# Spacing of the background steps that broadcast the per-token RMS factor in phase 1

A Trainium2 kernel in Tile, reviewed for correctness before it was run.

## The reference

~~~python
import jax, jax.numpy as jnp
from jax import lax
import numpy as np
D_MODEL = 1024
BATCH = 1
SEQ = 2048
DEPTH = 1
GRID_W = 64
MEM_TOKENS = 256
MLSTM_HEADS = 4
MLSTM_QK_DIM = 64
MLSTM_V_DIM = 128
MLSTM_CHUNK = 64
MLSTM_CONV = 5
NA_HEADS = 8
NA_HEAD_DIM = 32
NA_WIN_ROWS = 8
NA_WIN_COLS = 16
MEM_HEADS = 4
MEM_HEAD_DIM = 64
N_BRANCH = 3
D_FF = 4 * D_MODEL
EPS = 1e-6
MLSTM_QK_W = MLSTM_HEADS * MLSTM_QK_DIM
MLSTM_V_W = MLSTM_HEADS * MLSTM_V_DIM
NA_W = NA_HEADS * NA_HEAD_DIM
MEM_W = MEM_HEADS * MEM_HEAD_DIM
IN_SPLITS = (2 * MLSTM_QK_W, MLSTM_V_W, MLSTM_V_W, 2 * MLSTM_HEADS, 2 * MLSTM_HEADS,
             3 * NA_W, MEM_W, N_BRANCH * D_MODEL)
D_IN = sum(IN_SPLITS)
kernel_name = 'hybrid_mlstm_natten_memxattn_block'
def rmsnorm(x, g):
    xf = x.astype(jnp.float32)
    y = xf * lax.rsqrt(jnp.mean(xf * xf, axis=-1, keepdims=True) + EPS)
    return (y * g.astype(jnp.float32)).astype(x.dtype)
def short_conv(x, w, b):
    c = x.shape[-1]
    y = lax.conv_general_dilated(
        x, w[:, None, :].astype(x.dtype), window_strides=(1,),
        padding=[(MLSTM_CONV // 2, MLSTM_CONV // 2)],
        dimension_numbers=('NWC', 'WIO', 'NWC'), feature_group_count=c)
    return y + b.astype(x.dtype)
def _mlstm_chunk_step(carry, inp):
    c_st, n_st, m_st = carry
    q, k, v, ig, lf = inp
    L = q.shape[-2]
    tril = jnp.tril(jnp.ones((L, L), dtype=bool))
    b = jnp.cumsum(lf, axis=-1)
    d_log = jnp.where(tril, b[..., :, None] - b[..., None, :] + ig[..., None, :], -jnp.inf)
    inter = b + m_st[..., None]
    m_t = jnp.maximum(inter, jnp.max(d_log, axis=-1))
    s = jnp.einsum('bhtd,bhsd->bhts', q, k) * jnp.exp(d_log - m_t[..., None])
    w_inter = jnp.exp(inter - m_t)
    num = (jnp.einsum('bhts,bhsv->bhtv', s, v)
           + w_inter[..., None] * jnp.einsum('bhvd,bhtd->bhtv', c_st, q))
    den = jnp.sum(s, axis=-1) + w_inter * jnp.einsum('bhd,bhtd->bht', n_st, q)
    h = num / jnp.maximum(jnp.abs(den), jnp.exp(-m_t))[..., None]
    b_last = b[..., -1]
    w_log = b_last[..., None] - b + ig
    m_new = jnp.maximum(b_last + m_st, jnp.max(w_log, axis=-1))
    decay = jnp.exp(b_last + m_st - m_new)
    ws = jnp.exp(w_log - m_new[..., None])
    c_new = decay[..., None, None] * c_st + jnp.einsum('bhs,bhsv,bhsd->bhvd', ws, v, k)
    n_new = decay[..., None] * n_st + jnp.einsum('bhs,bhsd->bhd', ws, k)
    return (c_new, n_new, m_new), h
def mlstm_chunkwise(q, k, v, ig, lf):
    bsz, s, nh, dk = q.shape
    dv = v.shape[-1]
    nc = s // MLSTM_CHUNK
    def chunks(a):
        a = a.reshape((bsz, nc, MLSTM_CHUNK, nh) + a.shape[3:])
        return jnp.swapaxes(jnp.moveaxis(a, 1, 0), 2, 3)
    init = (jnp.zeros((bsz, nh, dv, dk), jnp.float32),
            jnp.zeros((bsz, nh, dk), jnp.float32),
            jnp.full((bsz, nh), -jnp.inf, jnp.float32))
    _, hs = lax.scan(_mlstm_chunk_step, init,
                     (chunks(q), chunks(k), chunks(v), chunks(ig), chunks(lf)))
    return jnp.swapaxes(jnp.moveaxis(hs, 0, 1), 2, 3).reshape(bsz, s, nh, dv)
def neighbourhood_attention(q, k, v, rpb):
    bsz, s, nh, dh = q.shape
    rows = s // GRID_W
    win_r = min(NA_WIN_ROWS, rows)
    grid = lambda a: a.reshape(bsz, rows, GRID_W, nh, dh)
    qg, kg, vg = grid(q), grid(k), grid(v)
    row_start = jnp.clip(jnp.arange(rows) - win_r // 2, 0, rows - win_r)
    cols = jnp.arange(GRID_W)
    col_idx = (jnp.clip(cols - NA_WIN_COLS // 2, 0, GRID_W - NA_WIN_COLS)[:, None]
               + jnp.arange(NA_WIN_COLS))
    col_off = col_idx - cols[:, None] + (NA_WIN_COLS - 1)
    def one_row(r):
        rs = row_start[r]
        q_row = lax.dynamic_index_in_dim(qg, r, axis=1, keepdims=False)
        k_win = lax.dynamic_slice_in_dim(kg, rs, win_r, axis=1)[:, :, col_idx]
        v_win = lax.dynamic_slice_in_dim(vg, rs, win_r, axis=1)[:, :, col_idx]
        row_off = rs + jnp.arange(win_r) - r + (NA_WIN_ROWS - 1)
        bias = rpb[:, row_off[None, :, None], col_off[:, None, :]]
        sc = (jnp.einsum('bchd,bicjhd->bhcij', q_row, k_win).astype(jnp.float32)
              + bias.astype(jnp.float32)[None])
        p = jax.nn.softmax(sc.reshape(bsz, nh, GRID_W, win_r * NA_WIN_COLS), axis=-1)
        p = p.reshape(sc.shape).astype(v.dtype)
        return jnp.einsum('bhcij,bicjhd->bchd', p, v_win)
    out = lax.map(one_row, jnp.arange(rows))
    return jnp.moveaxis(out, 0, 1).reshape(bsz, s, nh * dh)
def memory_cross_attention(q, mem_n, w_mem_kv, g_mem_q, g_mem_k):
    bsz, s, _ = q.shape
    m = mem_n.shape[1]
    k, v = jnp.split(mem_n @ w_mem_kv, 2, axis=-1)
    q = rmsnorm(q.reshape(bsz, s, MEM_HEADS, MEM_HEAD_DIM), g_mem_q) * (MEM_HEAD_DIM ** -0.5)
    k = rmsnorm(k.reshape(bsz, m, MEM_HEADS, MEM_HEAD_DIM), g_mem_k)
    v = v.reshape(bsz, m, MEM_HEADS, MEM_HEAD_DIM)
    sc = jnp.einsum('bshd,bmhd->bhsm', q, k).astype(jnp.float32)
    p = jax.nn.softmax(sc, axis=-1).astype(v.dtype)
    return jnp.einsum('bhsm,bmhd->bshd', p, v).reshape(bsz, s, MEM_W)
def hybrid_layer(x, mem, g_mix, w_in, conv_w, conv_b, b_igate, b_fgate, g_mlstm, w_proj_mlstm,
                 g_na_q, g_na_k, rpb, w_proj_na, g_mem, w_mem_kv, g_mem_q, g_mem_k,
                 w_proj_mem, w_out, g_ffn, w_up, w_down):
    bsz, s, _ = x.shape
    h = rmsnorm(x, g_mix)
    z = h @ w_in
    split_idx = np.cumsum(np.array(IN_SPLITS))[:-1]
    qk_m, v_m, o_m, i_pre, f_pre, qkv_na, q_mem, gate_pre = jnp.split(z, split_idx, axis=-1)
    qk_m = jax.nn.silu(short_conv(qk_m, conv_w, conv_b))
    q_m, k_m = jnp.split(qk_m, 2, axis=-1)
    q_m = q_m.reshape(bsz, s, MLSTM_HEADS, MLSTM_QK_DIM).astype(jnp.float32) * (MLSTM_QK_DIM ** -0.5)
    k_m = k_m.reshape(bsz, s, MLSTM_HEADS, MLSTM_QK_DIM).astype(jnp.float32)
    vv = v_m.reshape(bsz, s, MLSTM_HEADS, MLSTM_V_DIM).astype(jnp.float32)
    i_log = i_pre.reshape(bsz, s, 2, MLSTM_HEADS).astype(jnp.float32) + b_igate.astype(jnp.float32)
    f_log = jax.nn.log_sigmoid(f_pre.reshape(bsz, s, 2, MLSTM_HEADS).astype(jnp.float32)
                               + b_fgate.astype(jnp.float32))
    flip = lambda a: jnp.flip(a, axis=1)
    h_fwd = mlstm_chunkwise(q_m, k_m, vv, i_log[:, :, 0], f_log[:, :, 0])
    h_bwd = flip(mlstm_chunkwise(flip(q_m), flip(k_m), flip(vv),
                                 flip(i_log[:, :, 1]), flip(f_log[:, :, 1])))
    h_m = rmsnorm(h_fwd + h_bwd, g_mlstm.reshape(MLSTM_HEADS, MLSTM_V_DIM))
    h_m = (h_m.reshape(bsz, s, MLSTM_V_W) * jax.nn.sigmoid(o_m.astype(jnp.float32))).astype(x.dtype)
    q_na, k_na, v_na = jnp.split(qkv_na.reshape(bsz, s, 3, NA_HEADS, NA_HEAD_DIM), 3, axis=2)
    q_na = rmsnorm(q_na[:, :, 0], g_na_q) * (NA_HEAD_DIM ** -0.5)
    k_na = rmsnorm(k_na[:, :, 0], g_na_k)
    h_na = neighbourhood_attention(q_na, k_na, v_na[:, :, 0], rpb)
    h_mem = memory_cross_attention(q_mem, rmsnorm(mem, g_mem), w_mem_kv, g_mem_q, g_mem_k)
    gates = jax.nn.sigmoid(gate_pre).reshape(bsz, s, N_BRANCH, D_MODEL)
    y = (gates[:, :, 0] * (h_m @ w_proj_mlstm)
         + gates[:, :, 1] * (h_na @ w_proj_na)
         + gates[:, :, 2] * (h_mem @ w_proj_mem))
    x = x + y @ w_out
    u = rmsnorm(x, g_ffn) @ w_up
    return x + jnp.square(jax.nn.relu(u)) @ w_down
def setup_inputs(seed: int = 0) -> dict:
    key = jax.random.key(seed)
    ks = jax.random.split(key, 24)
    nrm = lambda k, shape, scale: jax.random.normal(k, shape, jnp.float32) * scale
    gain = lambda k, shape: 1.0 + 0.1 * jax.random.normal(k, shape, jnp.float32)
    L = DEPTH
    f_bias = (jnp.linspace(3.0, 6.0, MLSTM_HEADS, dtype=jnp.float32)[None, None, :]
              + nrm(ks[8], (L, 2, MLSTM_HEADS), 0.1))
    return {
        'x': nrm(ks[0], (BATCH, SEQ, D_MODEL), 1.0),
        'mem': nrm(ks[1], (BATCH, MEM_TOKENS, D_MODEL), 1.0),
        'g_mix': gain(ks[2], (L, D_MODEL)),
        'w_in': nrm(ks[3], (L, D_MODEL, D_IN), D_MODEL ** -0.5),
        'conv_w': nrm(ks[4], (L, MLSTM_CONV, 2 * MLSTM_QK_W), MLSTM_CONV ** -0.5),
        'conv_b': nrm(ks[5], (L, 2 * MLSTM_QK_W), 0.02),
        'b_igate': nrm(ks[6], (L, 2, MLSTM_HEADS), 0.1),
        'b_fgate': f_bias,
        'g_mlstm': gain(ks[7], (L, MLSTM_V_W)),
        'w_proj_mlstm': nrm(ks[9], (L, MLSTM_V_W, D_MODEL), MLSTM_V_W ** -0.5),
        'g_na_q': gain(ks[10], (L, NA_HEAD_DIM)),
        'g_na_k': gain(ks[11], (L, NA_HEAD_DIM)),
        'rpb': nrm(ks[12], (L, NA_HEADS, 2 * NA_WIN_ROWS - 1, 2 * NA_WIN_COLS - 1), 0.1),
        'w_proj_na': nrm(ks[13], (L, NA_W, D_MODEL), NA_W ** -0.5),
        'g_mem': gain(ks[14], (L, D_MODEL)),
        'w_mem_kv': nrm(ks[15], (L, D_MODEL, 2 * MEM_W), D_MODEL ** -0.5),
        'g_mem_q': gain(ks[16], (L, MEM_HEAD_DIM)),
        'g_mem_k': gain(ks[17], (L, MEM_HEAD_DIM)),
        'w_proj_mem': nrm(ks[18], (L, MEM_W, D_MODEL), MEM_W ** -0.5),
        'w_out': nrm(ks[19], (L, D_MODEL, D_MODEL), D_MODEL ** -0.5),
        'g_ffn': gain(ks[20], (L, D_MODEL)),
        'w_up': nrm(ks[21], (L, D_MODEL, D_FF), D_MODEL ** -0.5),
        'w_down': nrm(ks[22], (L, D_FF, D_MODEL), D_FF ** -0.5),
    }
def reference(x, mem, g_mix, w_in, conv_w, conv_b, b_igate, b_fgate, g_mlstm, w_proj_mlstm,
              g_na_q, g_na_k, rpb, w_proj_na, g_mem, w_mem_kv, g_mem_q, g_mem_k,
              w_proj_mem, w_out, g_ffn, w_up, w_down):
    for l in range(DEPTH):
        x = hybrid_layer(x, mem, g_mix[l], w_in[l], conv_w[l], conv_b[l], b_igate[l], b_fgate[l],
                         g_mlstm[l], w_proj_mlstm[l], g_na_q[l], g_na_k[l], rpb[l], w_proj_na[l],
                         g_mem[l], w_mem_kv[l], g_mem_q[l], g_mem_k[l], w_proj_mem[l], w_out[l],
                         g_ffn[l], w_up[l], w_down[l])
    return x
_drawn_inputs = setup_inputs
def setup_inputs(seed=0):
    import zlib
    import numpy as np
    out = dict(_drawn_inputs(seed))
    spreads = {}
    factors = {'conv_b': 32.004,
     'b_igate': 64.0,
     'g_na_q': 6.629,
     'g_na_k': 6.582,
     'rpb': 28.737,
     'g_mem': 6.754,
     'g_mem_q': 8.0,
     'g_mem_k': 8.0,
     'g_mlstm': 7.255}
    for name, (base, spread) in spreads.items():
        noise = np.random.default_rng([zlib.crc32(name.encode()), seed]).standard_normal(out[name].shape)
        drawn = base * np.exp(spread * noise) if base else spread * noise
        out[name] = __import__('jax').numpy.asarray(drawn.astype(out[name].dtype))
    for name, factor in factors.items():
        out[name] = (out[name] * factor).astype(out[name].dtype)
    return out
~~~

## The kernel before

This version passed the check below.

Parts that the change does not touch are left out, as marked.

~~~python
import contextlib
import functools
import numpy as np
import concourse.bass as bass
from concourse import mybir
F32 = mybir.dt.float32
F32R = mybir.dt.float32r
BF16 = mybir.dt.bfloat16
AF = mybir.ActivationFunctionType
ALU = mybir.AluOpType
AX = mybir.AxisListType
PSUM = bass.MemoryType.PSUM
DRAM = bass.MemoryType.DRAM
D = 1024
S = 2048
TB = 512
LOW, LATER, LATER_A, SOON = 100, 60, 60, 40
START_2, ROWS_2 = 20, 8
ALONE = 6
CUT = 384
PAD = 256
EV = {1: 2, 2: 2, 3: 8}
XT = 2
PREP_V = 2
RMS_0, MEM_LOAD = 2, 2
NA_LATER, NA_VALUES = 5, 3
NAB = 4
LATER_3 = 4
STORE = 'sync'
WSP, WRAW, AHEAD = 5, 3, 5
NB = S // TB
SCRATCH = 1024
EPS = 1e-6
NEG = -1e30
FF = 4096
ROWS, GW = 32, 64
GATES_1, GATES_2 = [2, 3], [1, 0]
SPILL = [0, 1]
NA_RATE = {0: 1, 1: 1, 2: 1, 3: 2}
# ... lines 40 to 62 left out
class Body:
# ... lines 64 to 72 left out
    def t(self, tag, shape, bufs, dt=F32):
        self.n += 1
        return self.p_a.tile(list(shape), dt, name=f"{tag}_{self.n}", tag=tag, bufs=bufs)
# ... lines 76 to 79 left out
    def ps(self, tag, shape=(128, 512)):
        self.n += 1
        return self.p_ps.tile(list(shape), F32, name=f"{tag}_{self.n}", tag=tag, padded_shape=[128, 512] if len(shape) == 2 else None)
# ... lines 83 to 123 left out
    def fetch(self, parts=1):
# ... lines 125 to 131 left out
        raw = self.p_w.tile([128, 1056], F32, name=f"wr_{self.n}", tag="wraw", bufs=WRAW)
        w = self.p_ws.tile([128, 2112], F32R, name=f"ws_{self.n}", tag="wsp", bufs=WSP)
# ... lines 134 to 151 left out
    def fetch_sums(self, i0, i1):
        nc = self.nc
        raw, ops = [], {}
        for i in (i0, i1):
            self.n += 1
            r = self.p_w.tile([128, 1056], F32, name=f"wr_{self.n}", tag="wraw", bufs=WRAW)[:, :1024]
# ... lines 158 to 160 left out
        for names in (("a11", "s2"), ("s1", "s3"), ("a12", "a22"), ("s4",)):
            self.n += 1
            w = self.p_ws.tile([128, 2112], F32R, name=f"ws_{self.n}", tag="wsp", bufs=WSP)
# ... lines 164 to 197 left out
    def run(self):
        tc = self.tc
        with tc.tile_pool(name="ws", bufs=1) as self.p_ws, \
             tc.tile_pool(name="h", bufs=1) as self.p_h, \
             tc.tile_pool(name="w", bufs=1) as self.p_w, \
             tc.tile_pool(name="c", bufs=1) as self.p_c, \
             tc.tile_pool(name="dr", bufs=1, space=DRAM) as self.p_d:
# ... lines 205 to 207 left out
    def pad(self, pool, n):
        self.n += 1
        self.nc.vector.memset(pool.tile([128, n // 4], F32, name=f"pad_{self.n}"), 0.0)
    def psum(self, fn, **bufs):
        with self.tc.tile_pool(name="ps" + fn.__name__, bufs=1, space=PSUM) as pool:
            self.p_ps = PsPool(pool, bufs)
            fn()
    def phases(self):
# ... lines 216 to 218 left out
        with tc.tile_pool(name="x", bufs=1) as self.p_x, \
             tc.tile_pool(name="p1", bufs=1) as self.p_a:
            self.ev_bufs = EV[1]
            self.psum(self.phase_1, mm=2, tr=3, mx=3)
        with tc.tile_pool(name="b", bufs=1) as self.p_b:
            self.pad(self.p_b, PAD)
            with tc.tile_pool(name="p2", bufs=1) as self.p_a:
                self.ev_bufs = EV[2]
                self.psum(self.phase_2, mm=2, pn=2, mx=4)
            with tc.tile_pool(name="p3", bufs=1) as self.p_a:
                self.ev_bufs = EV[3]
                self.psum(self.phase_3, mm=8)
    def consts(self):
        nc, a = self.nc, self.a
        ct = lambda name, shape, dt=F32: self.p_c.tile(shape, dt, name=name)
        self.ident = ct("ident", [128, 128])
        nc.vector.memset(self.ident, 0.0)
        nc.gpsimd.affine_select(out=self.ident, in_=self.ident, compare_op=ALU.not_equal, fill=1.0,
                                base=0, pattern=[[-1, 128]], channel_multiplier=1)
        self.ones = ct("ones", [128, 128])
        nc.vector.memset(self.ones, 1.0)
        self.mhalf = ct("mhalf", [128, 16])
        nc.vector.memset(self.mhalf, -0.5)
        self.gbc = ct("gbc", [128, D])
    def scratch(self):
        d = lambda name, shape, dt=F32: self.p_d.tile(shape, dt, name=name)
        self.scr = dict(
            qk=d("s_qk", [128, 4, S]),
            v=[d(f"s_v{b}", [TB, 512]) for b in range(NB)],
            og=[d(f"s_o{b}", [TB, 512]) for b in range(NB)],
            gate=[d(f"s_g{b}", [24, 128, TB]) for b in range(NB)],
            rb=d("s_rb", [128, TB]),
            qs=d("s_qs", [128, 8, 2, 2, 2, 128]),
            ks=d("s_ks", [128, 2, 2, S]),
            vna=d("s_vna", [2, ROWS, 40, 256]),
            hf=[d(f"s_hf{c}", [128, 512]) for c in range(S // 128)],
            sk=[d(f"s_sk{c}", [128, 6, 128]) for c in range(S // 128)],
            hna=d("s_hna", [128, 2, 2, S]),
            hmem=d("s_hmem", [128, 2, 2, S]),
            ig=d("s_ig", [8, S]),
            fg=d("s_fg", [8, S]),
            lf=d("s_lf", [8, S]),
            w=[[d(f"s_w{i}{b}", [4, TB]) for b in range(NB)] for i in range(2)],
            r=[[d(f"s_r{i}{b}", [4, 4, 128]) for b in range(NB)] for i in range(2)],
            hm=[d(f"s_hm{b}", [128, 8, TB]) for b in range(NB)],
            hT={b: d(f"s_hT{b}", [128, 2, 8, TB]) for b in SPILL},
            x2=[d(f"s_x2{b}", [8, 128, TB]) for b in range(NB)],
            a=[[d(f"s_a{i}{q}", [128, 3, 2, TB]) for q in range(FF // 512)] for i in range(NB // 2)],
            s=[[d(f"s_s{i}{q}", [128, 4, 2, TB]) for q in range(FF // 512)] for i in range(NB // 2)],
            t=[d(f"s_t{q}", [128, 2, 2, 2, 512]) for q in range(FF // 512)],
        )
    def rstd(self, ss, n, tag, factor=1.0):
        nc = self.nc
        k = ss.shape[1]
        self.n += 1
        r = self.sm_pool(tag).tile([128, k], F32, name=f"rs_{self.n}", tag="rs" + tag, bufs=4)
        nc.gpsimd.tensor_scalar(r, ss, factor ** -2 / n, factor ** -2 * EPS, ALU.mult, ALU.add)
        nc.gpsimd.tensor_tensor(r, r, self.mhalf[:, :k], ALU.pow)
        return r
    def small(self, k, tag):
        self.n += 1
        return self.sm_pool(tag).tile([128, k], F32, name=f"sm_{self.n}", tag=f"sm{tag}{k}", bufs=9 if k < 16 else 6)
    def sm_pool(self, tag):
        return self.p_a if tag == "l" else self.p_c
    def phase_1(self):
        nc, a = self.nc, self.a
        p_a = self.p_a
        nc.scalar.activation(p_a.tile([128, 16], F32, name="warm"), self.mhalf, AF.Exp)
        self.xorder = [(b, t) for b in range(1, NB) for t in range(4)]
        self.xhs = []
        self.hT = self.p_h.tile([128, 2, 8, TB], F32R, name="hT", tag="hT", bufs=1)
        self.streams = [self.unit_stream(self.qkq, [(1, 3)]), self.unit_stream(self.memq, [(3,), (3,)]), self.na_stream()]
        w = self.first_loads()
        self.bif = p_a.tile([16, 1], F32, name="bif")
        nc.sync.dma_start(self.bif, a["b_if"])
        cw = p_a.tile([128, 4, 6], F32, name="cw")
        nc.sync.dma_start(cw, a["conv_wb"])
        self.cw = p_a.tile([128, 4, 6], F32, name="cws")
        nc.vector.tensor_scalar(self.cw[:, 0:2], cw[:, 0:2], 1.0 / 16, None, ALU.mult)
        nc.vector.tensor_scalar(self.cw[:, 2:4], cw[:, 2:4], 0.5, None, ALU.mult)
        self.nsb = [p_a.tile([128, 480], F32, name=f"nsb{i}") for i in range(3)]
        for x in self.nsb:
            nc.vector.memset(x, 0.0)
        self.halo = p_a.tile([128, 4, 4], F32, name="halo")
        nc.vector.memset(self.halo, 0.0)
        gna = p_a.tile([128, 2], F32, name="gna_raw")
        nc.sync.dma_start(gna, a["g_na"])
        self.gna = p_a.tile([128, 2], F32, name="gna")
        nc.vector.tensor_scalar(self.gna[:, 0:1], gna[:, 0:1], 32 ** -0.5, None, ALU.mult)
        nc.vector.tensor_copy(self.gna[:, 1:2], gna[:, 1:2])
        self.first_tiles(w)
        for b in range(NB):
            self.na_rate = NA_RATE[b]
            self.block_a(b)
        self.aux_end = self.na_end = True
        self.drain()
    def prep_x(self):
        if self.xorder:
            nc = self.nc
            b, t = self.xorder.pop(0)
            xt = self.x_tile(self.a["xT"][4 * b + t]).rearrange("p (k t) -> p k t", k=8)
            rb = self.rb[:, t * 128:(t + 1) * 128]
            for k in range(8):
                nc.vector.scalar_tensor_tensor(xt[:, k], xt[:, k], self.gmix[:, k:k + 1], rb, ALU.mult, ALU.mult)
            self.xhs.append((xt, t))
    def trans_x(self, later=1):
        if self.xhs:
            xh, t = self.xhs.pop(0)
            self.jobs += [None] * (later - len(self.jobs) - 1)
            for g in range(2):
                self.jobs.append(lambda g=g: self.split_part(xh[:, 4 * g:4 * g + 4], self.hT, t, g))
    def split_part(self, p, dst, t, g):
        nc = self.nc
        hi = dst[:, 0, 4 * g:4 * g + 4, t * 128:(t + 1) * 128]
        lo = dst[:, 1, 4 * g:4 * g + 4, t * 128:(t + 1) * 128]
        nc.scalar.activation(hi, p, AF.Copy)
        nc.vector.tensor_tensor(lo, p, hi.bitcast(F32), ALU.subtract)
    def rms_x(self, b):
        nc = self.nc
        ss = self.small(4, "x")
        load = lambda t: self.x_tile(self.a["x"][b * TB + t * 128:b * TB + t * 128 + 128])
        xs = [load(0)]
        yield
        xs.append(load(1))
        for t in range(4):
            yield
            xt = xs[t]
            nc.scalar.activation(xt, xt, AF.Square, accum_out=ss[:, t:t + 1])
            if t < 2:
                xs.append(load(t + 2))
        yield
        r = self.rstd(ss, D, "x")
        yield
        self.rb = self.gbc[:, b % 2 * TB:(b % 2 + 1) * TB]
        dg = self.t("zna", [128, 512], 4).rearrange("p (t c) -> p t c", t=4)
        nc.vector.tensor_tensor(dg, self.ident.unsqueeze(1).to_broadcast([128, 4, 128]),
                                r.unsqueeze(2).to_broadcast([128, 4, 128]), ALU.mult)
        for _ in range(4):
            yield
        p = self.ps("tr")
        nc.tensor.matmul(p, self.ones, dg.rearrange("p t c -> p (t c)"), start=True, stop=True)
        nc.scalar.activation(self.rb, p, AF.Copy)
    def x_tile(self, src):
        self.n += 1
        xt = self.p_x.tile([128, D], F32, name=f"xt_{self.n}", tag="xt", bufs=XT)
        self.nc.sync.dma_start(xt, src)
        return xt
    def lhs_tok(self, hT, k, t):
        sl = slice(t * 128, (t + 1) * 128)
        return hT[:, 0, k, sl], hT[:, 1, k, sl]
    def tok_group(self, lhsT, w, t, cols=slice(0, 512), every=2):
        p = self.ps("mm")[:, :cols.stop - cols.start]
        for k in range(8):
            wk = w[k // 2]
            self.mm3(p, self.lhs_tok(lhsT, k, t), (wk[:, 0, k % 2, cols], wk[:, 1, k % 2, cols]), k == 0, k == 7)
            if k % every == every - 1:
                self.tick()
        return p
    def ch_group(self, w, rhs, cuts=(0, TB)):
        p = self.ps("mm")
        for c0, c1 in zip(cuts, cuts[1:]):
            for k in range(8):
                self.mm3(p[:, c0:c1], (w[:, 0, k], w[:, 1, k]), (rhs[:, 0, k, c0:c1], rhs[:, 1, k, c0:c1]), k == 0, k == 7)
                if k % 2 and c0 == 0:
                    self.tick()
        return p
    def block_a(self, b):
        nc, a = self.nc, self.a
        hT = self.hT
        rt = lambda t: self.r0[:, t:t + 1] if b == 0 else 1.0
        w = self.take(4) if b else ()
        for t in range(4) if b else ():
            if t == 0:
                self.trans_x()
            p = self.tok_group(hT, w, t)
            z = self.t("zna", [128, 512], 4)
            self.out = nc.scalar.activation(z, p, AF.Copy).ins,
            self.qkq.append(self.na_qk(b, t, z.rearrange("p (a b) -> p a b", b=32)))
        if b == 0:
            mem = self.mem_load()
            self.jobs += [lambda: next(mem, None)] * 16
        if b + 1 < NB:
            rms = self.rms_x(b + 1)
            self.jobs += [lambda: next(rms, None), None] * 8 + [lambda: next(rms, None)] * 5
        if b in SPILL:
            for k in range(8):
                self.jobs += [lambda k=k: self.store(self.scr["hT"][b][:, :, k], hT[:, :, k].bitcast(F32)), None]
        for c in range(4):
            self.conv(b, c, self.ch_group(self.take(1)[0], hT))
        if b == 0:
            self.mem_kv()
        w = self.take(4)
        zif = self.t("zif", [128, 4, 16], 1)
        for t in range(4):
            p = self.tok_group(hT, w, t, slice(0, 256), 4)
            s = self.ev()[:, 0:256]
            self.out = nc.scalar.activation(s, p, AF.Copy, scale=rt(t)).ins,
            for half in range(2):
                for r in range(2):
                    p0 = r * 64 + half * 24
                    self.store(self.scr["vna"][half, 8 * b + 2 * t + r], s[p0:p0 + 40])
            p = self.tok_group(hT, w, t, slice(256, 528), 4)
            z = self.t("zm", [128, 256], 4)
            v = nc.vector.tensor_scalar(z, p[:, 0:256], rt(t), None, ALU.mult) if b == 0 else nc.vector.tensor_copy(z, p[:, 0:256])
            self.out = v.ins, nc.scalar.activation(zif[:, t], p[:, 256:272], AF.Copy, scale=rt(t)).ins
            self.memq.append(self.mem_unit(b, t, z))
        for g in {0: [0], 1: [1, 2], 2: [3, 4], 3: [5, 6, 7]}[b]:
            self.na_ready.append(g)
        self.jobs += [None, None, lambda: self.if_rows(b, zif)]
        w, sums = self.take(4), None
        for t in range(4):
            if t == PREP_V and b + 1 < NB and b not in GATES_1:
                self.prep_x()
            p = self.tok_group(hT, w, t)
            s = self.ev()
            self.out = nc.scalar.activation(s, p, AF.Copy, scale=rt(t)).ins,
            self.store(self.scr["v"][b][t * 128:(t + 1) * 128], s)
            if b == NB - 1 and t % 2 == 0:
                sums = sums or self.sums_down(15)
                sums = next(sums, None) and sums
        if b in GATES_1:
            sums, qs = None, list(range(7)) if b + 1 < NB else list(range(7, 15))
            for j in range(24):
                if j == 22 and b + 1 < NB:
                    self.prep_x()
                self.gate(b, j)
                if j < 21 or b + 1 == NB:
                    if j % 3 != 2:
                        sums = sums or self.sums_down(qs.pop(0))
                        sums = next(sums, None) and sums
        gml = self.gbc[:, b % 2 * TB:(b % 2 + 1) * TB]
        nc.sync.dma_start(gml, a["g_mlstm"])
        w = self.take(4)
        for t in range(4):
            if t:
                self.trans_x()
            if t < 3:
                self.prep_x()
            p = self.tok_group(hT, w, t)
            s = self.ev()
            self.out = nc.scalar.activation(s, p, AF.Tanh, scale=0.5 if b else self.r0[:, 4 + t:5 + t]).ins,
            nc.vector.scalar_tensor_tensor(s, s, 1.0, gml, ALU.add, ALU.mult)
            self.store(self.scr["og"][b][t * 128:(t + 1) * 128], s)
            if b == NB - 1:
                ts = slice(t * 128, (t + 1) * 128)
                src = self.scr["hT"][GATES_2[0]]
                if t < 3:
                    nc.sync.dma_start(hT[:, :, :, ts].bitcast(F32), src[:, :, :, ts])
                else:
                    for k in range(0, 8, 2):
                        for l in range(2):
                            nc.sync.dma_start(hT[:, l, k:k + 2, ts].bitcast(F32), src[:, l, k:k + 2, ts])
    def sums_down(self, q):
        nc = self.nc
        r = [self.x_tile(self.a["w_units"][self.down[half * FF // 256 + q][0]]) for half in range(2)]
        yield True
        prio = self.tc.cur_priority
        self.tc.cur_priority = prio + LOW
        (b11, b21), (b12, b22) = ((x[:, 0:512], x[:, 512:1024]) for x in r)
        for out, x, y in ((b12, b12, b11), (b22, b22, b12), (b21, b21, b22), (b11, b22, b11)):
            nc.vector.tensor_tensor(out, x, y, ALU.subtract)
        for half in range(2):
            self.store(self.scr["t"][q // 2][:, half, :, q % 2], r[half].rearrange("p (n c) -> p n c", n=2))
# ... lines 482 to 506 left out
    def phase_2(self):
        nc, a = self.nc, self.a
        hB = self.p_b.tile([128, 2, 8, TB], F32R, name="hB", tag="B", bufs=1)
# ... lines 510 to 554 left out
    def conv(self, b, c, p):
# ... lines 556 to 559 left out
        z = self.p_a.tile([128, TB + 6], F32, name=f"cz_{self.n}", tag="cz", bufs=3)
# ... lines 561 to 571 left out
        y = self.p_a.tile([128, TB + 2], F32, name=f"cy_{self.n}", tag="cy", bufs=2)[:, :n]
# ... lines 573 to 575 left out
        th = self.p_a.tile([128, TB + 2], F32, name=f"ct_{self.n}", tag="cy", bufs=2)[:, :n]
# ... lines 577 to 582 left out
    def ml_consts(self):
        nc, p = self.nc, self.p_a
        t = lambda name, shape, dt=F32: p.tile(shape, dt, name=name)
# ... lines 586 to 596 left out
    def row(self, tag, shape, bufs=2):
        self.n += 1
        return self.p_a.tile(list(shape), F32, name=f"{tag}_{self.n}", tag=tag, bufs=bufs)
# ... lines 600 to 669 left out
    def ml_chunk(self, d, c):
# ... lines 671 to 676 left out
        R = self.rows[d, b]
# ... lines 678 to 742 left out
        C = self.state[d]
# ... lines 744 to 893 left out
    def na_load_qk(self, g, hg, kr0, nr):
        nc = self.nc
        q = self.p_a.tile([96, 4, 256], F32R, name=f"naq{g}_{hg}", tag="naq", bufs=2)
        k = self.p_a.tile([96, 4, 11 * 64], F32R, name=f"nak{g}_{hg}", tag="nak", bufs=2)
# ... lines 898 to 916 left out
    def na_load_v(self):
# ... lines 918 to 921 left out
        g, hg, half, nr = u["g"], u["hg"], u["half"], u["nk"] // 40
        kr0 = min(max(4 * g - 4, 0), 24)
        nc = self.nc
        vt = self.p_a.tile([120, 4, 128], F32, name=f"nav{g}_{hg}_{half}", tag="nav", bufs=2)
        src = self.scr["vna"][half, kr0:kr0 + nr, :, hg * 128:(hg + 1) * 128].rearrange("r k c -> (r k) c")
        nf = nr // 3
        nc.sync.dma_start(vt[:, :nf], src[:nf * 120].rearrange("(j p) c -> p j c", p=120))
        nc.sync.dma_start(vt[:nr % 3 * 40, nf], src[nf * 120:])
        u["vt"] = vt
    def na_bias(self, u, h):
        bias = self.p_a.tile([128, 440], F32, name=f"nab{u['g']}_{u['hg']}_{u['half']}_{h}", tag="nab", bufs=NAB)
        pat = {0: 1, 7: 2}.get(u["g"], 0)
        self.nc.sync.dma_start(bias[:, :u["nk"]], self.a["rpb"][pat, u["half"], u["hg"] * 4 + h, :, :u["nk"]])
        u["bias"].append(bias)
    def na_scores(self, u, h):
        nc = self.nc
        q, k = u["qk"]
        nk, c0 = u["nk"], 24 * u["half"]
        psc = self.ps("mx")
        kl = k[:, h, :nk // 40 * 64].rearrange("p (r c) -> p r c", c=64)[:, :, c0:c0 + 40]
        nc.tensor.matmul(psc[:, :nk], q[:, h, u["half"] * 128:u["half"] * 128 + 128], kl, start=True, stop=True)
        self.nsb.append(self.nsb.pop(0))
        sb = self.nsb[0]
        mx = self.small(1, "n")
        nc.vector.tensor_tensor_reduce(sb[:, :nk], psc[:, :nk], u["bias"][h][:, :nk], -1.0, 3e38, ALU.add, ALU.min, mx)
        sm = self.small(1, "n")
        nc.scalar.activation(sb[:, :nk], sb[:, :nk], AF.Exp, scale=-1.0, bias=mx, accum_out=sm)
        rs = self.small(1, "n")
        nc.vector.reciprocal(rs, sm)
        nc.vector.tensor_scalar(sb[:, :nk], sb[:, :nk], rs, None, ALU.mult)
        kp = len(u["kts"]) * 120
        if u["g"] == 7:
            nc.vector.memset(sb[:, nk:kp], 0.0)
        return u, h, sb
    def na_transpose(self, u, h, sb):
        nc = self.nc
        nkt = len(u["kts"])
        ptp = self.ps("tr", (128, 4, 128))
        for j in range(nkt):
            nc.tensor.transpose(ptp[0:120, j], sb[:, j * 120:(j + 1) * 120], self.ident)
        pt = self.t("npt", [120, 4, 128], 5)
        if h % 2 == 0:
            nc.scalar.activation(pt[:, :nkt], ptp[0:120, :nkt], AF.Copy)
        else:
            nc.vector.tensor_copy(pt[:, :nkt], ptp[0:120, :nkt])
        u["pts"].append(pt)
    def na_values(self, u):
        nc = self.nc
        g, hg, half, ho, kts, pts = (u[x] for x in ("g", "hg", "half", "ho", "kts", "pts"))
        po = self.ps("mx")[:, 0:128]
        for j, (r0, n) in enumerate(kts):
            for h in range(4):
                nc.tensor.matmul(po[h * 32:(h + 1) * 32], u["vt"][:n * 40, j, h * 32:(h + 1) * 32], pts[h][:n * 40, j],
                                 start=j == 0, stop=j == len(kts) - 1, tile_position=(0, h * 32))
        self.na_vfree += 1
        self.na_load_v()
        hv = ho.rearrange("p l (r c) -> p l r c", c=64)[:, :, :, half * 32:half * 32 + 32]
        pv = po.rearrange("p (r c) -> p r c", c=32)
        nc.scalar.activation(hv[:, 0], pv, AF.Copy)
        nc.vector.tensor_tensor(hv[:, 1], pv, hv[:, 0].bitcast(F32), ALU.subtract)
        if half == 1:
            self.store(self.scr["hna"][:, :, hg, g * 256:(g + 1) * 256], ho.bitcast(F32))
    def first_loads(self):
        nc, a, p_a = self.nc, self.a, self.p_a
        warm = self.ps("mx")
        for _ in range(9):
            nc.tensor.matmul(warm[:, 0:128], self.ones, self.ones, start=True, stop=True)
        self.gmix = p_a.tile([128, 8], F32, name="gmix")
        nc.scalar.dma_start(self.gmix, a["gT_mix"])
        xs = [p_a.tile([128, 4 * 704], F32, name=f"xs{i}", tag="nak", bufs=2)[:, :2 * D].rearrange("p (t c) -> p t c", t=2) for i in range(2)]
        src = [a["xT"][2 * i:2 * i + 2].rearrange("t p c -> p t c") for i in range(2)]
        def split(i, k):
            hi, lo = (self.hT[:, l, k, i * 256:i * 256 + 256].rearrange("p (t c) -> p t c", t=2) for l in range(2))
            x, g = xs[i][:, :, k * 128:(k + 1) * 128], self.gmix[:, k:k + 1]
            nc.scalar.activation(hi, x, AF.Copy, scale=g)
            nc.vector.scalar_tensor_tensor(lo, x, g, hi.bitcast(F32), ALU.mult, ALU.subtract)
        later, self.later = self.later, 0
        for k in range(0, 8, 2):
            if k == 0:
                self.fetch(2)
            cs = slice(k * 128, k * 128 + 256)
            (nc.sync if k else nc.scalar).dma_start(xs[0][:, :, cs], src[0][:, :, cs])
            for i in (k, k + 1):
                split(0, i)
            if k:
                self.fetch()
        for k in range(0, 8, 4):
            cs = slice(k * 128, k * 128 + 512)
            nc.sync.dma_start(xs[1][:, :, cs], src[1][:, :, cs])
        self.later = later
        self.xr = []
        for t in range(4):
            self.n += 1
            x = self.x_tile(a["x"][t * 128:t * 128 + 128]) if t < 2 else p_a.tile([128, D], F32, name=f"xr{t}", tag="naq", bufs=2)
            if t > 1:
                nc.sync.dma_start(x, a["x"][t * 128:t * 128 + 128])
            self.xr.append(x)
        for k in range(8):
            split(1, k)
        w = self.take(4)
        gq = p_a.tile([128, 2], F32, name="gmqk_raw")
        nc.sync.dma_start(gq, a["g_mem_qk"])
        self.gmqk = p_a.tile([128, 2], F32, name="gmqk")
        nc.vector.tensor_scalar(self.gmqk[:, 0:1], gq[:, 0:1], 0.125, None, ALU.mult)
        nc.vector.tensor_copy(self.gmqk[:, 1:2], gq[:, 1:2])
        self.gmem = p_a.tile([128, 8], F32, name="gmem")
        nc.sync.dma_start(self.gmem, a["g_mem"])
        self.mk = p_a.tile([128, 2, 2, 256], F32R, name="mk")
        self.mv = p_a.tile([128, 2, 256], F32, name="mv")
        self.r0 = p_a.tile([128, 8], F32, name="r0")
        return w
    def first_rms(self):
        nc = self.nc
        ss = self.small(4, "x")
        for t, x in enumerate(self.xr):
            nc.scalar.activation(x, x, AF.Square, accum_out=ss[:, t:t + 1])
            yield
        r = self.rstd(ss, D, "x")
        nc.gpsimd.tensor_copy(self.r0[:, 0:4], r)
        nc.gpsimd.tensor_scalar(self.r0[:, 4:8], r, 0.5, None, ALU.mult)
        yield
        self.rb0 = self.gbc[:, 0:TB]
        dg = self.ev().rearrange("p (t c) -> p t c", t=4)
        nc.vector.tensor_tensor(dg, self.ident.unsqueeze(1).to_broadcast([128, 4, 128]),
                                r.unsqueeze(2).to_broadcast([128, 4, 128]), ALU.mult)
        for _ in range(4):
            yield
        p = self.ps("tr")
        nc.tensor.matmul(p, self.ones, dg.rearrange("p t c -> p (t c)"), start=True, stop=True)
        nc.scalar.activation(self.rb0, p, AF.Copy)
        self.store(self.scr["rb"], self.rb0)
    def first_tiles(self, w):
        nc, hT = self.nc, self.hT
        rms = self.first_rms()
        self.jobs += [None] * RMS_0 + [lambda: next(rms, None)] * 10
        zs = [self.t("zna", [128, 512], 4) for _ in range(4)]
        unit = lambda t: self.qkq.append(self.na_qk(0, t, zs[t].rearrange("p (a b) -> p a b", b=32)))
        ps = [self.ps("mx") for _ in range(2)]
        for k in range(8):
            wk = w[k // 2]
            for t in range(2):
                self.mm3(ps[t], self.lhs_tok(hT, k, t), (wk[:, 0, k % 2], wk[:, 1, k % 2]), k == 0, k == 7)
            self.tick()
        self.out = tuple(nc.scalar.activation(z, p, AF.Copy).ins for z, p in zip(zs, ps))
        for t in (2, 3):
            p = self.tok_group(hT, w, t)
            self.out = nc.scalar.activation(zs[t], p, AF.Copy).ins,
            unit(t - 2)
        unit(2)
        unit(3)
    def mem_load(self):
        nc, a, p_a = self.nc, self.a, self.p_a
        raw = [p_a.tile([128, D], F32, name=f"memT{i}", tag="naq", bufs=2) for i in range(2)]
        for i in range(2):
            nc.sync.dma_start(raw[i].rearrange("p (k t) -> p k t", k=4), a["memT"][i * 512:(i + 1) * 512].rearrange("(k p) t -> p k t", p=128))
        yield
        mt = [self.x_tile(a["mem"][t * 128:t * 128 + 128]) for t in range(2)]
        self.memT = [p_a.tile([128, 4 * 704], F32R, name=f"memh{i}", tag="nak", bufs=2)[:, :2 * D].rearrange("p (k t) -> p k t", k=8)
                     for i in range(2)]
        for _ in range(MEM_LOAD):
            yield
        for k in range(8):
            x, g = raw[k // 4][:, k % 4 * 256:k % 4 * 256 + 256], self.gmem[:, k:k + 1]
            hi, lo = (m[:, k] for m in self.memT)
            nc.scalar.activation(hi, x, AF.Copy, scale=g)
            nc.vector.scalar_tensor_tensor(lo, x, g, hi.bitcast(F32), ALU.mult, ALU.subtract)
            yield
        ss = self.small(2, "x")
        for t in range(2):
            nc.scalar.activation(mt[t], mt[t], AF.Square, accum_out=ss[:, t:t + 1])
        self.rm = self.rstd(ss, D, "m")
    def mem_kv(self):
        nc = self.nc
        w = self.take(4)
        ps = [self.ps("mx") for _ in range(2)]
        for k in range(8):
            wk = w[k // 2]
            for t in range(2):
                ts = slice(t * 128, (t + 1) * 128)
                self.mm3(ps[t], tuple(m[:, k, ts] for m in self.memT), (wk[:, 0, k % 2], wk[:, 1, k % 2]), k == 0, k == 7)
            self.tick()
        out = []
        for t, p in enumerate(ps):
            z = self.t("zm", [128, 256], 4)
            out.append(nc.scalar.activation(z, p[:, 0:256], AF.Copy).ins)
            out.append(nc.vector.tensor_copy(self.mv[:, t], p[:, 256:512]).ins)
            self.memq.append(self.mem_keys(t, z, self.rm[:, t:t + 1]))
        self.out = tuple(out)
    def mem_keys(self, t, z, rm):
        nc = self.nc
        nc.vector.tensor_scalar(z, z, rm, None, ALU.mult)
        nc.vector.tensor_scalar(self.mv[:, t], self.mv[:, t], rm, None, ALU.mult)
        yield from self.mem_norm(z)
        yield
        yield
        self.mem_trans(z, self.mk[:, :, :, t * 128:(t + 1) * 128], self.gmqk[:, 1:2])
    def mem_norm(self, z):
        nc = self.nc
        z4 = z.rearrange("p (h e) -> p h e", h=4)
        sq = self.t("sq", [128, 16, 32], 1).rearrange("p (h x) e -> p h (x e)", h=4)[:, :, 0:64]
        nc.scalar.activation(sq, z4, AF.Square)
        ss = self.small(4, "m")
        nc.vector.tensor_reduce(ss, sq, AX.X, ALU.add)
        r = self.rstd(ss, 64, "m")
        yield
        nc.gpsimd.tensor_tensor(z4, z4, r.unsqueeze(2).to_broadcast([128, 4, 64]), ALU.mult)
    def mem_trans(self, z, dst, g):
        nc = self.nc
        pt = self.ps("tr", (128, 4, 128))[:, 0:2]
        for p in range(2):
            nc.tensor.transpose(pt[:, p], z[:, p * 128:(p + 1) * 128], self.ident)
        nc.scalar.activation(dst[:, 0], pt, AF.Copy, scale=g)
        nc.vector.scalar_tensor_tensor(dst[:, 1], pt, g, dst[:, 0].bitcast(F32), ALU.mult, ALU.subtract)
    def mem_unit(self, b, t, z):
        nc = self.nc
        yield from self.mem_norm(z)
        yield
        q = self.t("mq", [128, 2, 2, 128], 2, F32R)
        self.mem_trans(z, q, self.gmqk[:, 0:1])
        yield
        es = []
        self.scored = True
        psc = [self.ps("mx", (128, 2, 256)) for _ in range(2)]
        for p in range(2):
            for i, (lq, lk) in enumerate(((0, 0), (0, 1), (1, 0))):
                for j in range(2):
                    js = slice(j * 64, j * 64 + 64)
                    nc.tensor.matmul(psc[j][:, p], q[js, lq, p], self.mk[js, lk, p], start=i == 0, stop=i == 2)
        nms, sms = ([self.small(2, "m") for _ in range(2)] for _ in range(2))
        for nm, pj in zip(nms, psc):
            nc.vector.tensor_reduce(nm, pj, AX.X, ALU.max, negate=True)
        for nm, sm, pj in zip(nms, sms, psc):
            e = self.t("me", [128, 2, 256], 4)
            for p in range(2):
                nc.scalar.activation(e[:, p], pj[:, p], AF.Exp, bias=nm[:, p:p + 1], accum_out=sm[:, p:p + 1])
            es.append(e)
        for e, sm in zip(es, sms):
            rs = self.small(2, "m")
            nc.vector.reciprocal(rs, sm)
            nc.vector.tensor_tensor(e, e, rs.unsqueeze(2).to_broadcast([128, 2, 256]), ALU.mult)
        yield
        yield
        ptp = []
        for e in es:
            tp = self.ps("tr", (128, 4, 128))
            for p in range(2):
                for kt in range(2):
                    nc.tensor.transpose(tp[:, 2 * p + kt], e[:, p, kt * 128:(kt + 1) * 128], self.ident)
            pT = self.t("mpT", [128, 4, 128], 4)
            nc.scalar.activation(pT, tp, AF.Copy)
            ptp.append(pT)
# ... lines 1173 to 1185 left out
    def phase_3(self):
        nc, a = self.nc, self.a
        X = self.p_a.tile([128, 5, 2, 4, TB], F32R, name="X")
# ... lines 1189 to 1191 left out
        self.gffn = self.p_a.tile([128, 8], F32, name="gffn")
# ... lines 1193 to 1197 left out
        B = self.p_b.tile([128, 2, 2, 4, TB], F32R, name="B", tag="B", bufs=1)
        self.X.update(b21=B[:, 0], t4=B[:, 1])
        for i in range(0, NB, 2):
            pair = order[i:i + 2]
            if i:
                self.hT = self.p_h.tile([128, 2, 8, TB], F32R, name="yT", tag="hT", bufs=1)
# ... lines 1204 to 1315 left out
    def up_tiles(self, i):
        u = self.p_h.tile([128, 8192], F32, name=f"u{i}", tag="hT", bufs=1)
# ... lines 1318 to 1361 left out
    def mlp_down(self, i, pair, then):
        nc = self.nc
        S, T, B = (lambda n: ("s", n)), (lambda h, n: ("t", h, n)), (lambda h, n: ("b", h, n))
# ... lines 1365 to 1367 left out
        acc = self.p_h.tile([128, 4, 4, 512], F32, name=f"acc{i}", tag="hT", bufs=1)
# ... lines 1369 to 1374 left out
        def fetch():
# ... lines 1376 to 1384 left out
            else:
                self.n += 1
                raws[1] = self.p_w.tile([128, 1056], F32, name=f"wr_{self.n}", tag="wraw", bufs=WRAW)[:, :1024].rearrange("p (u c) -> p u c", u=2)
# ... lines 1388 to 1443 left out
class PsPool:
    def __init__(self, pool, bufs):
        self.pool, self.bufs = pool, bufs
    def tile(self, shape, dt, name, tag, padded_shape=None):
# ... lines 1448 to 1450 left out
        t = self.pool.tile([128, 512], dt, name=name, tag=tag, bufs=self.bufs[tag])
# ... lines 1452 to 1472 left out
def layout(inp):
# ... lines 1474 to 1481 left out
    return dict(
# ... lines 1483 to 1486 left out
        g_na=np.stack([np.tile(g["g_na_q"], 4), np.tile(g["g_na_k"], 4)], axis=1),
        g_mem_qk=np.stack([np.tile(g["g_mem_q"], 2), np.tile(g["g_mem_k"], 2)], axis=1),
        rpb=_rpb_layout(g["rpb"]))
def kernel(**inputs):
# ... lines 1491 to 1495 left out
    for k, v in layout({k: np.asarray(v) for k, v in inputs.items()}).items():
        v = np.ascontiguousarray(v)
        arrays[f"in_{k}_dram"] = v
        a[k] = nc.dram_tensor(f"in_{k}_dram", v.shape, mybir.dt.from_np(v.dtype), kind="ExternalInput").ap()
    a["out"] = nc.dram_tensor("out_0_dram", (D, S), F32, kind="ExternalOutput").ap()
# ... lines 1501 to 1505 left out
~~~

## The change

The RMS factor of each token is turned into a row broadcast by a ones-matrix matmul over a diagonal tile, inside the generators `first_rms` and `rms_x`, which the job queue advances between the main matmuls. The change puts more steps between the VectorE write of the diagonal tile `dg` and the matmul that reads it. With the longer gap, TensorE should not reach that matmul before the GpSimd and VectorE work behind it is done, so the main matmul stream keeps running.

~~~diff
--- before.py
+++ after.py
@@ -352,9 +352,9 @@
         self.rb = self.gbc[:, b % 2 * TB:(b % 2 + 1) * TB]
         dg = self.t("zna", [128, 512], 4).rearrange("p (t c) -> p t c", t=4)
         nc.vector.tensor_tensor(dg, self.ident.unsqueeze(1).to_broadcast([128, 4, 128]),
                                 r.unsqueeze(2).to_broadcast([128, 4, 128]), ALU.mult)
-        for _ in range(4):
+        for _ in range(7):
             yield
         p = self.ps("tr")
         nc.tensor.matmul(p, self.ones, dg.rearrange("p t c -> p (t c)"), start=True, stop=True)
         nc.scalar.activation(self.rb, p, AF.Copy)
@@ -1043,9 +1043,9 @@
         self.rb0 = self.gbc[:, 0:TB]
         dg = self.ev().rearrange("p (t c) -> p t c", t=4)
         nc.vector.tensor_tensor(dg, self.ident.unsqueeze(1).to_broadcast([128, 4, 128]),
                                 r.unsqueeze(2).to_broadcast([128, 4, 128]), ALU.mult)
-        for _ in range(4):
+        for _ in range(7):
             yield
         p = self.ps("tr")
         nc.tensor.matmul(p, self.ones, dg.rearrange("p t c -> p (t c)"), start=True, stop=True)
         nc.scalar.activation(self.rb0, p, AF.Copy)
~~~

## The check

The check is the build for the chip, then a run in the instruction-level simulator with its race detector on. The run must end, and the outputs must be finite and agree with the reference within bounds. The ways it can end:

A. it passes
B. a data race: two accesses to the same memory (SBUF, PSUM or DRAM) that nothing orders, a PSUM bank conflict among them
C. a semaphore race: a wait that different increments can meet, or an increment or clear that is not ordered with a wait and can change what the wait sees
D. deadlock or hang: instructions wait on each other for ever, whether the build finds the cycle, the simulator stops, or the run times out
E. NaN or inf turns up in an output or on the way
F. wrong values: finite, but they differ from the reference by more than the check allows
G. a read of memory that was never written or still holds another tile's data, or an access out of bounds
H. the build refuses the kernel: no space, an operand or instruction that the hardware rules do not allow, or a check of the builder such as low-precision accumulation
I. the chip stops the program with an error

## The review, before the run

Both hunks change only how many times a generator suspends before its last piece of work. The operands, shapes and engines of that work stay the same. What needs checking is whether each generator is still resumed often enough to reach its end, so resumes are counted against yields.

**`first_rms`.** Four yields come from the loop over `self.xr` and one follows the `r0` writes. The last loop gave four and now gives seven. A generator with n yields needs n + 1 `next` calls to run its tail. Before, that was 9 yields and 10 calls; now it is 12 yields and 13 calls.

The only driver is `self.jobs += [None] * RMS_0 + [lambda: next(rms, None)] * 10`. `rms` is local to `first_tiles`, so nothing else shown can resume it. Call 5 computes `r` and `self.r0`, call 6 sets `self.rb0` and writes `dg`, and call 10 stops at the fifth of the seven yields. Three calls are missing. The ones-matmul, `nc.scalar.activation(self.rb0, p, AF.Copy)` and `self.store(self.scr["rb"], self.rb0)` are never emitted.

**`rms_x`.** One yield follows `load(0)`, four come from the loop, one precedes `rstd` and one follows it, then the last loop. Before, that was 11 yields and 12 calls; now it is 14 yields and 15 calls.

The driver is `[lambda: next(rms, None), None] * 8 + [lambda: next(rms, None)] * 5`, which gives 13 calls. The old version had one call to spare and the new one is two short. Call 8 sets `self.rb` and builds `dg`; call 13 stops at the sixth of seven yields. The matmul and the copy into `self.rb` are never emitted for blocks 1, 2 and 3. `self.drain()` can run queued jobs, but it has no extra `next` entries for these generators.

**Who reads the missing data.** `prep_x` takes `rb = self.rb[:, t * 128:(t + 1) * 128]` and feeds it to `scalar_tensor_tensor` for every x tile of blocks 1 to 3. The attribute exists after call 8, so Python raises nothing; it names `gbc[:, 512:1024]` for block 1.

The first such `prep_x` is at `t == PREP_V` in block 0's value group. `consts` allocates `gbc` and never fills it. The first `g_mlstm` load comes later in block 0 and covers only columns 0 to 511. So nothing has written columns 512 to 1023 when `prep_x` reads them.

The block-0 half is worse placed still. `self.rb0` is probably read in the omitted conv body, since block 0's `hT` is not normalised, and the scratch `rb` is probably read in phase 2. Neither has a writer now.

In later blocks the stale half of `gbc` would hold `g_mlstm` instead of the RMS factors, which would give finite wrong scales. The unwritten read in block 0 comes first.

**Checked and found safe.**
- `r0` is written at call 5 in both versions, so the token-major scaling of block 0 is intact.
- `dg` becomes a tile written and never read. Its slot in `zna` or the `ev` tag is free after that write, so no slot deadlock follows.
- The `tr` PSUM tile is requested only after the last yield, so an unfinished generator leaves no bank half used.
- `mem_load` still has its own 16 calls: 1 + 2 + 8 yields need 12.
- Ordering between engines is derived from tile accesses, so a longer gap adds no race. The Trainium skill's TensorE page says matmuls start and complete in program order.
- No numerics, dtype or access pattern changes.

The place that deserves the least trust is the pair of fixed `next` counts, 10 and 13, against 13 and 15 needed. The symptom is a read of `gbc` with no prior write. The simulator's NaN fill makes a NaN report the nearest alternative.

Chances: A 0.02, B 0.02, C 0.01, D 0.04, E 0.24, F 0.04, G 0.58, H 0.04, I 0.01.

Forecast: G

## The result

The version read memory that it had not written, or went out of bounds.

~~~text
RuntimeError: Attempt to read data for sbuf tensor gbc_82 (id: 10) accessed memory that's uninitialized
~~~

## The repair

A later version passed the same check. Against the failing version:

~~~diff
--- before.py
+++ after.py
@@ -347,19 +347,19 @@
             if t < 2:
                 xs.append(load(t + 2))
         yield
         r = self.rstd(ss, D, "x")
         yield
         self.rb = self.gbc[:, b % 2 * TB:(b % 2 + 1) * TB]
         dg = self.t("zna", [128, 512], 4).rearrange("p (t c) -> p t c", t=4)
         nc.vector.tensor_tensor(dg, self.ident.unsqueeze(1).to_broadcast([128, 4, 128]),
                                 r.unsqueeze(2).to_broadcast([128, 4, 128]), ALU.mult)
-        for _ in range(7):
+        for _ in range(4):
             yield
         p = self.ps("tr")
         nc.tensor.matmul(p, self.ones, dg.rearrange("p t c -> p (t c)"), start=True, stop=True)
         nc.scalar.activation(self.rb, p, AF.Copy)
     def x_tile(self, src):
         self.n += 1
         xt = self.p_x.tile([128, D], F32, name=f"xt_{self.n}", tag="xt", bufs=XT)
         self.nc.sync.dma_start(xt, src)
         return xt
@@ -1047,19 +1047,19 @@
         for _ in range(7):
             yield
         p = self.ps("tr")
         nc.tensor.matmul(p, self.ones, dg.rearrange("p t c -> p (t c)"), start=True, stop=True)
         nc.scalar.activation(self.rb0, p, AF.Copy)
         self.store(self.scr["rb"], self.rb0)
     def first_tiles(self, w):
         nc, hT = self.nc, self.hT
         rms = self.first_rms()
-        self.jobs += [None] * RMS_0 + [lambda: next(rms, None)] * 10
+        self.jobs += [None] * RMS_0 + [lambda: next(rms, None)] * 13
         zs = [self.t("zna", [128, 512], 4) for _ in range(4)]
         unit = lambda t: self.qkq.append(self.na_qk(0, t, zs[t].rearrange("p (a b) -> p a b", b=32)))
         ps = [self.ps("mx") for _ in range(2)]
         for k in range(8):
             wk = w[k // 2]
             for t in range(2):
                 self.mm3(ps[t], self.lhs_tok(hT, k, t), (wk[:, 0, k % 2], wk[:, 1, k % 2]), k == 0, k == 7)
             self.tick()
         self.out = tuple(nc.scalar.activation(z, p, AF.Copy).ins for z, p in zip(zs, ps))
~~~

## Which parts matter

Each of these was run through the same check:

- only the part of the repair at lines 356 to 356 (from `for _ in range(7):`) of the failing version: read memory that it had not written, or went out of bounds, as before
- only the part of the repair at lines 1056 to 1056 (from `self.jobs += [None] * RMS_0 + [lambda: next(rms, None)] * 10`) of the failing version: read memory that it had not written, or went out of bounds, as before

## Why

Both generators are resumed a fixed number of times. The change made each need three more resumes and left the counts alone. A generator with n yields reaches the code after its last yield only on call n + 1.

**`first_rms`.** The loop over `self.xr` gives four yields and one follows the `r0` writes. The last loop went from four yields to seven, so the total went from 9 to 12 and the calls needed from 10 to 13. The driver was `[lambda: next(rms, None)] * 10`, an exact fit before. Call 10 now stops at the fifth of the seven yields. The ones-matmul, the copy into `self.rb0` and `self.store(self.scr["rb"], self.rb0)` are never emitted, so `gbc[:, 0:512]` holds no broadcast factor.

**`rms_x`.** One yield follows `load(0)`, four come from the loop, and one stands on each side of the `rstd` call. With the last loop the total went from 11 to 14, and the calls needed from 12 to 15. The driver, `[lambda: next(rms, None), None] * 8 + [lambda: next(rms, None)] * 5`, makes 13 calls. Call 13 stops at the sixth of the seven yields. The copy into `self.rb` is never emitted for blocks 1, 2 and 3.

**From there to the message.** In `rms_x`, `self.rb` is assigned on call 8, before the missing tail, so `prep_x` finds the attribute and builds without complaint. For block 1 it names `gbc[:, 512:1024]`. `consts` allocates `gbc` without filling it. The `g_mlstm` load of block 0 covers only columns 0 to 511. When `prep_x` runs at `t == PREP_V` in block 0's value group, nothing shown has written the columns it reads. The simulator's report of `sbuf tensor gbc_82` as uninitialized fits that read. The block-0 half also has no writer among the lines shown until that `g_mlstm` load; any reader of it before that load is not among the lines shown.

**The repair.** One hunk puts the `rms_x` loop back to `range(4)`: 12 calls needed, 13 made. The other raises the `first_rms` driver from 10 to 13 calls: 13 needed, 13 made, and the longer gap stays. Each hunk lets the missing matmul and copy be emitted, so both cure the fault rather than silence the check. Neither is idle: each was run alone and still failed with the same kind of result. So each short count is enough by itself to bring that kind of result.

**Not settled.** The message names the tensor but no columns. It does not say whether the first bad read was of the block-0 half or of the half `prep_x` uses. The exact messages of the two partial runs are not printed. The first hunk alone may fail on `gbc` or on the scratch `rb`, which also loses its only shown writer. Keeping seven yields in `rms_x` and raising its count to at least 15 calls would satisfy the arithmetic, but was not run; the added calls would also have to come early enough for `prep_x`.

## On a chip

Yes, by the code: the matmul and copy are absent from the program, so `prep_x` would scale block 1 by whatever those bytes held. It would scale blocks 2 and 3 by `g_mlstm`, which blocks 0 and 1 load into the same halves of `gbc`, giving wrong values with nothing in the code to report them. No chip run is shown.

## The review in hindsight

The review was right, in cause and in letter. The deciding step was counting yields against the fixed number of `next` calls: "10 and 13, against 13 and 15 needed". It then followed the missing copy to `prep_x` and checked that `consts` never fills `gbc` and that the first `g_mlstm` load covers only columns 0 to 511. It also saw that `self.rb` is assigned before the tail, which is why nothing fails while the kernel is built.

"The unwritten read in block 0 comes first" sets that read against the finite wrong scales of later blocks, and the order of the blocks bears it out. The review did not say whether the `prep_x` read or the one "probably read in the omitted conv body" comes first. The `conv` calls stand before the value group in `block_a`, so the latter could be earlier, and the message does not settle it. The partial runs show that the `first_rms` shortage alone is also enough to fail. The forecast does not depend on that order.

## What to carry to other kernels

When work after a generator's last yield is driven by a counted list of `next` calls, any change in the number of yields must be checked against that count: n yields need n + 1 calls. `next(g, None)` hides a surplus of calls, and a shortage raises nothing either; the tail's instructions are just never emitted. Do the count for each generator separately, since here correcting only one of the two still failed.
